# A change to a kernel

A Trainium2 kernel in raw Bass. Each change is traced through the code before it is run; then its result is given, and at the end why.

## The inputs

From the reference program:

~~~python
D_MODEL = 1024
BATCH = 1
SEQ = 256
DEPTH = 1
DEC_BATCH = 1
DEC_SEQ = 1024
PAST_LEN = 256
GRID_W = 64
ROPE_THETA = 10000.0
NORM_EPS = 1e-6
MLA_HEADS = 4
QK_NOPE = 128
QK_ROPE = 64
V_HEAD = 128
Q_LORA = 384
KV_LORA = 256
MLA_WIDTH = MLA_HEADS * V_HEAD
SSM_HEADS = 8
SSM_HEAD_DIM = 64
SSM_WIDTH = SSM_HEADS * SSM_HEAD_DIM
SSM_GROUPS = 2
D_STATE = 128
D_CONV = 3
CHUNK = 128
CONV_DIM = SSM_WIDTH + 2 * SSM_GROUPS * D_STATE
MIX_WIDTH = MLA_WIDTH + SSM_WIDTH
IN_WIDTH = Q_LORA + KV_LORA + QK_ROPE + SSM_WIDTH + CONV_DIM + 2 * SSM_HEADS
D_FF = -(-8 * D_MODEL // (3 * 256)) * 256
Q_BLOCK = 128
kernel_name = "hybrid_mla_ssd_prefix_dit_step"
_drawn_inputs = setup_inputs
def setup_inputs(seed: int = 0) -> dict:
    key = jax.random.key(seed)
    ks = iter(jax.random.split(key, 32))
    nrm = lambda shape, s=1.0: jax.random.normal(next(ks), shape, jnp.float32) * s
    gain = lambda shape: 1.0 + 0.1 * jax.random.normal(next(ks), shape, jnp.float32)
    u = jax.random.uniform(next(ks), (DEPTH, 2, SSM_HEADS), jnp.float32)
    dt0 = jnp.exp(u * (math.log(0.1) - math.log(0.001)) + math.log(0.001))
    dt_bias = dt0 + jnp.log(-jnp.expm1(-dt0))
    a_log = jnp.log(jax.random.uniform(next(ks), (DEPTH, 2, SSM_HEADS), jnp.float32, 1.0, 16.0))
    return {
        "x_prompt": nrm((BATCH, SEQ, D_MODEL)),
        "x_sample": nrm((DEC_BATCH, DEC_SEQ, D_MODEL)),
        "cache_ckv": nrm((DEC_BATCH, DEPTH, PAST_LEN, KV_LORA)),
        "cache_krope": nrm((DEC_BATCH, DEPTH, PAST_LEN, QK_ROPE)),
        "state_ssm": nrm((DEC_BATCH, DEPTH, 2, SSM_HEADS, SSM_HEAD_DIM, D_STATE), 0.1),
        "c": nrm((DEC_BATCH, D_MODEL)),
        "c_ctx": nrm((D_MODEL,)),
        "w_mod": nrm((DEPTH, D_MODEL, 6 * D_MODEL), D_MODEL ** -0.5),
        "b_mod": nrm((DEPTH, 6 * D_MODEL), 0.01),
        "g_pre_mix": gain((DEPTH, D_MODEL)),
        "g_post_mix": gain((DEPTH, D_MODEL)),
        "w_in": nrm((DEPTH, D_MODEL, IN_WIDTH), D_MODEL ** -0.5),
        "g_q": gain((DEPTH, Q_LORA)),
        "w_uq": nrm((DEPTH, Q_LORA, MLA_HEADS * (QK_NOPE + QK_ROPE)), Q_LORA ** -0.5),
        "g_kv": gain((DEPTH, KV_LORA)),
        "w_ukv": nrm((DEPTH, KV_LORA, MLA_HEADS * (QK_NOPE + V_HEAD)), KV_LORA ** -0.5),
        "conv_w": nrm((DEPTH, D_CONV, CONV_DIM), D_CONV ** -0.5),
        "conv_b": nrm((DEPTH, CONV_DIM), 0.01),
        "dt_bias": dt_bias,
        "a_log": a_log,
        "d_skip": gain((DEPTH, SSM_HEADS)),
        "g_ssm_out": gain((DEPTH, SSM_WIDTH)),
        "w_out": nrm((DEPTH, MIX_WIDTH, D_MODEL), MIX_WIDTH ** -0.5),
        "g_pre_ffn": gain((DEPTH, D_MODEL)),
        "g_post_ffn": gain((DEPTH, D_MODEL)),
        "w_gate": nrm((DEPTH, D_MODEL, D_FF), D_MODEL ** -0.5),
        "w_up": nrm((DEPTH, D_MODEL, D_FF), D_MODEL ** -0.5),
        "w_down": nrm((DEPTH, D_FF, D_MODEL), D_FF ** -0.5),
    }
def setup_inputs(seed=0):
    import zlib
    import numpy as np
    out = dict(_drawn_inputs(seed))
    spreads = {}
    factors = {'cache_ckv': 5.022,
     'cache_krope': 8.0,
     'b_mod': 3.304,
     'g_q': 8.0,
     'conv_b': 4.158,
     'd_skip': 22.349,
     'state_ssm': 53.891}
    for name, (base, spread) in spreads.items():
        noise = np.random.default_rng([zlib.crc32(name.encode()), seed]).standard_normal(out[name].shape)
        drawn = base * np.exp(spread * noise) if base else spread * noise
        out[name] = __import__('jax').numpy.asarray(drawn.astype(out[name].dtype))
    for name, factor in factors.items():
        out[name] = (out[name] * factor).astype(out[name].dtype)
    return out
~~~

## The kernel

This version passes the check below. Parts that the changes do not touch are left out, as marked.

~~~python
import itertools
from contextlib import ExitStack
import concourse.bass as bass
from concourse import mybir
P = 128
F32 = mybir.dt.float32
F32R = mybir.dt.float32r
BF16 = mybir.dt.bfloat16
ALU = mybir.AluOpType
ACT = mybir.ActivationFunctionType
AX_X = mybir.AxisListType.X
D = 1024
KD = D // P
N_LAT, N_PROMPT, N_CACHE = 1024, 256, 256
T = N_LAT + N_PROMPT
NT = T // P
NT_LAT = N_LAT // P
BLOCKS = [(0, 512), (512, 512), (1024, 256)]
# ... lines 19 to 21 left out
KQ, KKV = Q_LORA // P, KV_LORA // P
# ... lines 23 to 46 left out
N_CONST = 708
class Chain:
    def __init__(self, eng, sem):
        self.eng, self.sem, self.n = eng, sem, 0
    def mark(self, ins):
        ins.then_inc(self.sem, 1)
        self.n += 1
    def wait(self, back=0):
        self.eng.wait_ge(self.sem, self.n - back)
    def link(self, ins):
        self.mark(ins)
        self.wait()
# ... lines 59 to 87 left out
class Turn:
    def __init__(self, L, xn, banks, full, hT_hi, hT_lo, scale_col, shift_col):
        self.L, self.xn, self.banks, self.full = L, xn, banks, full
# ... lines 91 to 94 left out
    def pe(self, pe, n, normed):
        b, k = self.steps[n]
        t0, w = BLOCKS[b][0] // P, BLOCKS[b][1] // P
        if k == 0:
            pe.wait_ge(normed, t0 + w)
        if n >= 2:
            pe.wait_ge(self.modulated, n - 1)
        for i in range(w):
            mm = pe.transpose(self.banks(n)[:, i * P:(i + 1) * P], self.xn[:, t0 + i, k * P:(k + 1) * P], self.L.ident)
        mm.then_inc(self.transposed, 1)
    def act(self, act, n, scaled):
        b, k = self.steps[n]
        w, g = BLOCKS[b][1], int(BLOCKS[b][0] >= N_LAT)
        if b == 0:
            act.wait_ge(scaled, k + 1)
        act.wait_ge(self.transposed, n + 1)
        if n >= 2:
            act.wait_ge(self.h_ready, n - 1)
        act.activation(self.full[:, n % 2, :w], self.banks(n)[:, :w], ACT.Identity,
                       bias=self.s[:, k, g:g + 1], scale=self.a[:, k, g:g + 1]).then_inc(self.modulated, 1)
    def dve(self, dve, n):
        b, k = self.steps[n]
        c0, w = BLOCKS[b]
        dve.wait_ge(self.modulated, n + 1)
        dve.tensor_copy(self.hi[:, k, c0:c0 + w], self.full[:, n % 2, :w]).then_inc(self.rounded, 1)
        dve.wait_ge(self.rounded, n + 1)
        dve.tensor_tensor(self.lo[:, k, c0:c0 + w], self.full[:, n % 2, :w],
                          self.hi[:, k, c0:c0 + w].bitcast(F32), ALU.subtract).then_inc(self.h_ready, 1)
class NormStage:
    def __init__(self, L, small, xn, junk):
# ... lines 125 to 127 left out
        self.x_loaded = [L.sem(f"n1_x_loaded{i}") for i in range(8 + (NT - 8) // 2)]
        self.squared, self.meansq, self.rstd_ready, self.xn_ready = (
            L.sem(f"n1_{n}") for n in ("squared", "meansq", "rstd_ready", "xn_ready"))
# ... lines 131 to 133 left out
    def load(self, eng, tile, t):
        eng.dma_start(self.xn[:, t, :], tile).then_inc(self.x_loaded[self.group(t)], 16)
    def act_square(self, act, t):
        act.wait_ge(self.x_loaded[self.group(t)], 16 if t < 8 else 32)
        if t >= 1:
            act.wait_ge(self.squared, t)
        act.activation(self.junk, self.xn[:, t, :], ACT.Square, accum_out=self.ssq[:, t:t + 1]).then_inc(self.squared, 1)
# ... lines 141 to 144 left out
    def dve_mean(self, dve, t):
        dve.wait_ge(self.squared, t + 1)
        dve.tensor_scalar(self.ms[:, t:t + 1], self.ssq[:, t:t + 1], 1.0 / D, EPS, ALU.mult,
                          ALU.add).then_inc(self.meansq, 1)
    def dve_scale(self, dve, t):
        dve.wait_ge(self.rstd_ready, t + 1)
        dve.tensor_scalar(self.xn[:, t, :], self.xn[:, t, :], self.rstd[:, t:t + 1], None,
                          ALU.mult).then_inc(self.xn_ready, 1)
class FirstMod:
    QUARTER = P // 4
    def __init__(self, L, raw, banks, psC, rows):
        self.L, self.raw, self.banks, self.psC, self.rows = L, raw, banks, psC, rows
        self.loaded = [L.sem(f"m1_w_loaded{i}") for i in range(KD)]
        self.product, self.row_ready, self.turned, self.col_ready, self.scaled = (
            L.sem(f"m1_{n}") for n in ("product", "row_ready", "turned", "col_ready", "scaled"))
    def load(self, eng, k):
        half = KD // 2 * MOD_W
        for h in range(2):
            eng.dma_start(self.raw(k)[:, h, :], self.L.dram["w_mod"][k][:, h * half:(h + 1) * half]
                          ).then_inc(self.loaded[k], 16)
# ... lines 165 to 174 left out
    def act_row(self, act, k):
        act.wait_ge(self.product, k + 1)
        if k >= 2:
            act.wait_ge(self.turned, k - 1)
        act.activation(self.rows[:, k % 2, :], self.banks[k % 2][:, :MOD_W], ACT.Copy).then_inc(self.row_ready, 1)
# ... lines 180 to 187 left out
    def dve_col(self, dve, k):
        both = slice(k, k + KD + 1, KD)
        L = self.L
        dve.wait_ge(self.turned, k + 1)
        dve.tensor_tensor(L.mod[:, both, :], self.psC[:, 0:4].rearrange("p (s g) -> p s g", s=2),
                          across(L.cols[:, C_BMOD + k:C_BMOD + k + KD + 1:KD], 2), ALU.add).then_inc(self.col_ready, 1)
        dve.wait_ge(self.col_ready, k + 1)
        dve.scalar_tensor_tensor(L.scale1[:, k, :], L.mod[:, KD + k, :], 1.0,
                                 L.cols[:, C_GPRE + k:C_GPRE + k + 1].to_broadcast([P, 2]), ALU.add, ALU.mult
                                 ).then_inc(self.scaled, 1)
class ModStage:
    QUARTER = P // 4
    def __init__(self, L, st, tag, first, last, banks, depth, slots):
        self.L, self.first, self.last, self.banks, self.depth, self.slots = L, first, last, banks, depth, slots
# ... lines 202 to 209 left out
        self.product, self.row_ready, self.turned, self.col_ready = (
            L.sem(f"{tag}_{n}") for n in ("product", "row_ready", "turned", "col_ready"))
# ... lines 212 to 216 left out
    def load(self, eng, j):
        i = j - self.first
        r = i % self.depth
        if i >= self.depth:
            eng.wait_ge(self.product, i + 1 - self.depth)
        eng.dma_start(flat(self.ring[:, r, :, :]), self.L.dram["w_mod"][j]).then_inc(self.loaded[r], 16)
# ... lines 223 to 228 left out
        for first in (0, 4):
# ... lines 230 to 253 left out
    def dve_col(self, dve, j):
        i = j - self.first
        dve.wait_ge(self.turned, i + 1)
        if self.is_gate(j):
            n = self.n_gates(j)
            if n >= 2:
                dve.wait_ge(self.row_out[n % 2], 16 * (n // 2))
            dve.tensor_copy(self.gate[:, n % 2, :], self.psC[0:2, :MOD_W]).then_inc(self.col_ready, 1)
        else:
            dve.tensor_tensor(self.L.mod[:, 2 * j:2 * j + 2, :], self.psC[:, 0:4].rearrange("p (s g) -> p s g", s=2),
                              across(self.L.cols[:, C_BMOD + 2 * j:C_BMOD + 2 * j + 2], 2),
                              ALU.add).then_inc(self.col_ready, 1)
# ... lines 266 to 270 left out
def split3(pe, out, w_hi, w_lo, x_hi, x_lo, first, last, onto=False):
    pe.matmul(out, w_hi, x_hi, start=first, stop=False, skip_group_check=onto)
    pe.matmul(out, w_hi, x_lo, start=False, stop=False, skip_group_check=onto)
    return pe.matmul(out, w_lo, x_hi, start=False, stop=last, skip_group_check=onto)
# ... lines 275 to 279 left out
def phase_front(L):
    nc = L.nc
    L.next_phase()
    with ExitStack() as st:
        raw = L.sb(st, "win_raw", [P, 2, KD, P])
        w_hi = L.sb(st, "win_hi", [P, 2, KD, P], F32R)
        w_lo = L.sb(st, "win_lo", [P, 2, KD, P], F32R)
        conv = L.sb(st, "conv_acc", [P, T])
# ... lines 288 to 290 left out
        rope_p = L.sb(st, "rope_prompt", [P, N_PROMPT])
# ... lines 292 to 298 left out
        psP = L.ps(st, "psP", [P, 2, 3, 512])
# ... lines 300 to 313 left out
        L.rows = in_hi
        L.last_mixed, L.st_out = in_hi[:, 4:8, (NT - 1) * P:NT * P], st_in
        L.table = at("rope_table", "hT_lo", 6 * T * 4, [P, T])
        L.wq_raw = at("wq_raw", "hT_lo", 7 * T * 4, [P, KQ, 256])
        L.wk_raw = at("wk_raw", "hT_lo", 7 * T * 4 + KQ * 1024, [P, KKV, P])
        L.wv_raw = at("wv_raw", "cache_in", 4096, [P, KKV, 256])
        L.early = [L.home["hT_hi"], L.home["hT_hi"] + 4 * T * 4, L.home["hT_lo"] + 6 * T * 4, L.home["hT_lo"] + 7 * T * 4,
                   L.home["hT_lo"] + 7 * T * 4 + KQ * 1024, L.home["cache_in"] + 4096]
# ... lines 322 to 326 left out
        cb = at("cb", "m2_w_hi", 14336, [P, 2, P])
        assert L.home["hT_lo"] == L.home["hT_hi"] + KD * T * 4
        staged = at("w_mod_staged", "hT_hi", 0, [P, 2, KD, T])
        L.cond_q = at("cond_q", "m2_w_lo", 0, [P, KD, P // 4])
        first_rows = at("m1_rows", "m2_row", 0, [P, 2, MOD_W])
        first = FirstMod(L, lambda k: staged[:, :, k, 0:KD // 2 * MOD_W], (mod.psM[:, 0, :], psP[:, 0, 1, :]),
                         mod.psC, first_rows)
        norm = NormStage(L, norm_small, L.xn, at("n1_junk", "cache_turned", 0, [P, D])[:])
        def turn_bank(n):
# ... lines 336 to 343 stand in the diff
         ip_consts, squares, summed, kvn_ready, qn_ready, out_copied) = (L.sem("ip_" + n) for n in (
             "win_hi", "win_lo", "used", "act_read", "dve_read", "conv_ready", "conv_read", "dve", "act", "mod_scale",
             "c_loaded", "t_loaded", "consts", "squares", "summed", "kvn_ready", "qn_ready", "out_copied"))
        kv_stored, kr_stored, q_stored, cache_stored, out_stored = (L.own_sem("ip_" + n) for n in (
            "kv_stored", "kr_stored", "q_stored", "cache_stored", "out_stored"))
        u_loaded = [L.own_sem(f"ss_u{i}") for i in range(2)]
        mix_stored, fin_out = (L.own_sem("ss_" + n) for n in ("mix_stored", "fin_out"))
        L.w_early, L.cache_in, L.kr_in = (L.own_sem("at_" + n) for n in ("w_early", "cache_in", "kr_in"))
        L.q_in, L.kv_in = ([L.own_sem(f"at_{n}_in{b}") for b in range(3)] for n in ("q", "kv"))
        L.mix_stored, L.fin_out = mix_stored, fin_out
        (ones_set, xwf_ready, st_loaded, st_turned, sch, z_done, z_copied, x_turned, x_copied, xw_ready, s_mm,
         s_ready, cb_done, cb_read, seg_done, exp_done, off_done, off_f_read, off_b_read, w_ready, diag_done, y_ready, squared,
         rstd_ready, yn_ready, y_turned, mix_ready, sf_ready, dec_ready, fin_mm, fin_cp, consts, pch) = (
             L.sem("ss_" + n) for n in (
                 "ones", "xwf_ready", "st_loaded", "st_turned", "sch", "z_done", "z_copied", "x_turned",
                 "x_copied", "xw_ready", "s_mm", "s_ready", "cb_done", "cb_read", "seg_done", "exp_done", "off_done",
                 "off_f_read", "off_b_read", "w_ready", "diag_done", "y_ready", "squared", "rstd", "yn_ready", "y_turned", "mix_ready",
# ... lines 361 to 363 left out
        table = L.dtT
# ... lines 365 to 370 left out
        pack = conv[:].rearrange("p (i c k) -> p i c k", i=2, c=NT)
        krow = lambda c: L.const[:, c:c + 16].unsqueeze(1).to_broadcast([P, NT, 16])
# ... lines 373 to 376 left out
        U_PIECES = [(which, c) for which in range(2) for c in range(0, NT, 2)]
        U_AT = {("q", 1): ((0, 1), (), (2, 3)), ("q", 2): ((4, 5), (6, 7), (8, 9))}
        U_BY = {("q", 1): 4, ("q", 2): 10}
        (swapped, dt_copied, dt_turned, dt_pe, dt_act, dt_dve, fch, packed, pack_clear, u_turned, u_read) = (
            L.sem("dt_" + n) for n in ("swapped", "copied", "turned", "pe", "act", "dve", "feats", "packed", "clear",
# ... lines 382 to 389 left out
        midway = lambda m: MODS[number[m]][0:1] if number.get(m) in MIDWAY else ()
        after = lambda m: MODS.get(number.get(m), ())[len(midway(m)):]
        splits = lambda m: SPLIT_AT.get(number.get(m), ())
# ... lines 393 to 408 left out
        psF = psP[:].rearrange("p a b n -> p (a b) n")
        Q = psF[:, 0:4, :]
        A = [psF[:, 4, :], psF[:, 5, :], mod.psM[:, 0, :], mod.psC[:]]
        def columns(m):
            ct = number.get(m)
# ... lines 414 to 416 left out
        def until(eng, m):
            eng.wait_ge(used, m + 1)
        def bank(m):
            return psP[:, m % 2, :, :]
        @block.sync
        def _(sp):
            def load(ct):
                if ct >= 2:
                    sp.wait_ge(lo_ready, ct - 1)
                sp.dma_start(raw[:, ct % 2, :, :], L.dram["w_in"][ct]).then_inc(loaded[ct % 2], 16)
            def x_load(t):
# ... lines 428 to 446 stand in the diff
            sp.dma_start(cc[:], L.dram["cache_ckv"][0, 0].rearrange("(a p) n -> p a n", p=P)).then_inc(c_loaded, 16)
            for r in range(2):
                sp.dma_start(cr[:, :, r, :], L.dram["cache_krope"][0, 0].rearrange("(a p) n -> p a n", p=P)
                             ).then_inc(c_loaded, 16)
            mod.load(sp, MOD_EARLY)
            for ct in range(N_TILES + N_Z - 2):
                nxt = tiles[ct + 1] if ct + 1 < N_TILES else None
                for n in midway(nxt):
                    mod.load(sp, MOD_EARLY + n)
                load(ct + 2)
                for n in after(nxt):
                    if n >= 1:
                        mod.load(sp, MOD_EARLY + n)
# ... lines 460 to 465 left out
            for dst, name in ((L.table, "rope_table"), (L.wq_raw, "w_uq"), (L.wk_raw, "w_uk"), (L.wv_raw, "w_uv")):
                src = L.dram[name] if name == "rope_table" else L.dram[name][0]
                sp.dma_start(dst[:], src).then_inc(L.w_early, 16)
# ... lines 469 to 483 left out
        def _(pool):
            pool.memset(norm.neghalf, -0.5).then_inc(ip_consts, 1)
# ... lines 486 to 490 left out
            for m, (kind, i) in enumerate(SEQUENCE):
                if kind == "kv" and i == 1:
                    until(pool, place["fold", 0])
                    pool.memset(conv[:], 0.0).then_inc(pack_clear, 1)
# ... lines 495 to 537 left out
            def rstd(c):
                pool.wait_ge(squared, c + 1)
                p.link(pool.tensor_scalar(ms[:, c:c + 1], ss[:, c:c + 1], 1.0 / SW, EPS, ALU.mult, ALU.add))
# ... lines 541 to 562 left out
        def _(act):
            chain = Chain(act, ach)
            def split(ct):
                act.wait_ge(loaded[ct % 2], 16 * (ct // 2 + 1))
                if not for_tile(ct):
                    n = ct - N_TILES
                    act.wait_ge(mod.product, last_mod)
                    act.activation(flat(wz_hi[:, 2 * n:2 * n + 2, :]), flat(raw[:, ct % 2, :, :]), ACT.Copy
                                   ).then_inc(hi_ready, 1)
                    return
                if ct >= 2:
                    until(act, tiles[ct - 2])
                act.activation(w_hi[:, ct % 2, :, :], raw[:, ct % 2, :, :], ACT.Copy).then_inc(hi_ready, 1)
            def square(src, dst):
# ... lines 577 to 596 stand in the diff
                turn.act(act, n, first.scaled)
            act.wait_ge(ip_consts, 3)
            for m, (kind, i) in enumerate(SEQUENCE):
                for ct in splits(m):
                    split(ct)
                src = flat(bank(m))[:, 0:T]
                if kind == "rope":
                    until(act, m)
                    act.wait_ge(turn.h_ready, 24)
                    act.activation(conv[64:128, :], src[0:64, :], ACT.Copy).then_inc(swapped, 1)
                    act.activation(dt_raw[64:80, :], src[64:80, :], ACT.Copy).then_inc(dt_copied, 1)
                if kind == "xbc":
# ... lines 609 to 619 left out
                    act.activation(L.xbcT[:, i, :], conv[:], ACT.Silu,
# ... lines 621 to 625 left out
                if kind == "kv":
                    chain.link(act.activation(L.xbcT[:, 6 + i, :], src, ACT.Copy))
                    act.sem_inc(act_read, 1)
                    square(6 + i, i)
                elif kind == "q":
# ... lines 631 to 635 left out
                    chain.link(act.activation(L.xbcT[:, 3 + i, :], src, ACT.Copy))
# ... lines 637 to 658 left out
                elif kind == "fold":
                    act.activation(L.xbcT[:, 2, :], src, ACT.Copy).then_inc(act_read, 1)
# ... lines 661 to 675 left out
            def constants(i):
# ... lines 677 to 683 left out
                elif i == 4:
                    act.activation(identb[:], L.ident, ACT.Copy).then_inc(consts, 1)
# ... lines 686 to 688 left out
                elif i == 6:
                    for a in range(4):
                        act.activation(ddiag[:, a, :], L.ident, ACT.Copy, scale=dskip[:, a:a + 1]).then_inc(consts, 1)
# ... lines 692 to 699 left out
            def square(c):
# ... lines 701 to 703 left out
                act.activation(yn[:], yv[:, c % 2, :], ACT.Square, accum_out=ss[:, c:c + 1]).then_inc(squared, 1)
            def scale(c):
                act.wait_ge(rstd_ready, c + 1)
                act.wait_ge(squared, c + 1)
# ... lines 708 to 731 left out
        def _(dve):
            chain = Chain(dve, dch)
            def split(ct):
                dve.wait_ge(hi_ready, ct + 1)
                if not for_tile(ct):
                    n = ct - N_TILES
                    dve.wait_ge(mod.product, last_mod)
                    dve.tensor_tensor(flat(wz_lo[:, 2 * n:2 * n + 2, :]), flat(raw[:, ct % 2, :, :]),
                                      flat(wz_hi[:, 2 * n:2 * n + 2, :]).bitcast(F32), ALU.subtract
                                      ).then_inc(lo_ready, 1)
                    return
                dve.tensor_tensor(w_lo[:, ct % 2, :, :], raw[:, ct % 2, :, :],
                                  w_hi[:, ct % 2, :, :].bitcast(F32), ALU.subtract).then_inc(lo_ready, 1)
# ... lines 745 to 756 left out
            def decays():
                dve.wait_ge(dt_turned, 1)
                f.link(dve.tensor_tensor(v, in_dt(psD), row(L.cols[:, C_DB:C_DB + 16]), ALU.add))
# ... lines 760 to 763 left out
                f.mark(dve.scalar_tensor_tensor(cq, w, 1.0, e, ALU.subtract, ALU.subtract))
                f.link(dve.tensor_scalar(t3, w, 0.5, -1.5, ALU.mult, ALU.add))
                f.link(dve.tensor_tensor(cq, cq, t3, ALU.mult))
                dve.wait_ge(dt_act, 3)
                f.link(dve.tensor_tensor(lw, lw, cq, ALU.add))
                f.link(dve.scalar_tensor_tensor(dt, v, 0.0, lw, ALU.max, ALU.add))
                dve.scalar_tensor_tensor(da, dt, -1.0, row(rate[:]), ALU.mult, ALU.mult).then_inc(dt_dve, 1)
                dve.tensor_scalar(w, dt, 2.0 ** -60, None, ALU.max).then_inc(dt_dve, 1)
            def weights():
                dve.wait_ge(dt_pe, 2)
                tot, cum = in_dt(psD), in_dt(psE)
                f.mark(dve.tensor_tensor(u, cum, krow(K_SA), ALU.mult))
                f.link(dve.tensor_tensor(t3, da, krow(K_SB), ALU.mult))
                f.link(dve.tensor_tensor(u, u, t3, ALU.add))
                dve.wait_ge(dt_act, 5)
                f.mark(dve.tensor_tensor(eoff, tot, krow(K_MT), ALU.mult))
                f.link(dve.tensor_tensor(wgt, tot, krow(K_MD), ALU.mult))
                f.mark(dve.tensor_tensor(eoff, eoff, u, ALU.add))
                f.link(dve.tensor_tensor(wgt, wgt, u, ALU.subtract))
                dve.sem_inc(dt_dve, 1)
                f.link(dve.tensor_tensor(w, w, v, ALU.min))
                f.link(dve.tensor_tensor(up, u, w, ALU.subtract))
                dve.wait_ge(pack_clear, 1)
                for i, x in enumerate((u, up)):
                    f.link(dve.tensor_copy(rnd[:], x))
                    f.link(dve.tensor_copy(pack[:, i, :, 0:16], rnd[:].bitcast(F32)))
                    dve.tensor_tensor(pack[:, i, :, 32:48], x, rnd[:].bitcast(F32), ALU.subtract).then_inc(packed, 1)
                    dve.wait_ge(packed, i + 1)
                dve.wait_ge(dt_act, 7)
                f.link(dve.tensor_tensor(wgt, wgt, dt, ALU.mult))
                assert f.n == F_ALL
            def take_u(n):
                which, c = U_PIECES[n]
                dve.wait_ge(u_turned, n + 1)
                dst = (u2, L.up2)[which]
                dve.tensor_copy(dst[0:64, c * P:(c + 2) * P], (psD, psE)[n % 2][0:64, :]).then_inc(u_read, 1)
            dve.wait_ge(cond_ready, 1)
# ... lines 801 to 823 stand in the diff
                turn.dve(dve, n)
                if n in X_LATER:
                    norm.dve_scale(dve, X_LATER[n])
            dve.wait_ge(turn.h_ready, 24)
            for m, (kind, i) in enumerate(SEQUENCE):
                for n in splits(m)[:1]:
                    split(n)
                for n in midway(m):
                    mod.dve_col(dve, MOD_EARLY + columns(m)[0])
                    mod.dve_row(dve, MOD_EARLY + n)
                for n in splits(m)[1:]:
                    split(n)
                src = flat(bank(m))
                if kind == "rope":
# ... lines 838 to 847 stand in the diff
                elif kind == "cache":
                    weights()
                elif kind == "sumkv":
                    for n in U_AT["q", 1][0]:
                        take_u(n)
                    invert(m, slice(0, T // 2))
                elif kind == "q" and i >= 1:
                    if i == 1:
                        invert(m - 1, slice(T // 2, T))
                    for n in itertools.chain(*U_AT[kind, i][2 - i:]):
# ... lines 858 to 862 left out
                elif kind == "out":
                    until(dve, m)
                    dve.tensor_copy(co[:], bank(m)[:, 0, :].rearrange("p (a n) -> p a n", a=2)).then_inc(out_copied, 1)
                    dve.tensor_copy(ko[:], bank(m)[:, 1, 0:256].rearrange("p (a n) -> p a n", a=2)[:, :, 0:ROPE]
# ... lines 867 to 869 left out
                elif kind == "xbc":
# ... lines 871 to 877 left out
                    chain.link(dve.tensor_scalar(conv[:], src[:, 0:T], tap[1], None, ALU.mult))
                    for a, b in ((0, N_LAT), (N_LAT, T)):
                        chain.mark(dve.scalar_tensor_tensor(conv[:, a + 1:b], src[:, a:b - 1], tap[0],
                                                            conv[:, a + 1:b], ALU.mult, ALU.add))
                    chain.wait()
                    for a, b in ((0, N_LAT), (N_LAT, T)):
                        chain.mark(dve.scalar_tensor_tensor(conv[:, a:b - 1], src[:, a + 1:b], tap[2],
                                                            conv[:, a:b - 1], ALU.mult, ALU.add))
                    chain.wait()
# ... lines 887 to 937 left out
            def next_state(c):
                dve.wait_ge(s_mm, NS + c + 1)
                if c == NT_LAT - 1:
                    f.link(dve.memset(sf[:, 1 - c % 2, :], 0.0))
                else:
                    dve.wait_ge(dec_ready, c + 1 - (c >= NT_LAT))
                    dst = fin[:, 0, :] if c == NT - 1 else sf[:, 1 - c % 2, :]
                    f.link(dve.tensor_tensor(dst, decayed[:], A[1], ALU.add))
                dve.sem_inc(sf_ready, 1)
            weights_in_chunk(0)
            for c in range(NT):
# ... lines 949 to 957 left out
                f.link(dve.tensor_tensor(yv[:, c % 2, :], yv[:, c % 2, :], off_b[:], ALU.add))
# ... lines 959 to 962 left out
                f.link(dve.tensor_tensor(yv[:, c % 2, :], yv[:, c % 2, :], A[3], ALU.add))
# ... lines 964 to 969 left out
        def _(pe):
            def turn_u(n):
                which, c = U_PIECES[n]
                pe.wait_ge(packed, which + 1)
                pe.wait_ge(dt_dve, 5)
                if n >= 2:
                    pe.wait_ge(u_read, n - 1)
                for j in range(2):
                    mm = pe.transpose((psD, psE)[n % 2][0:64, j * P:(j + 1) * P], pack[:, which, c + j, :], L.ident)
                mm.then_inc(u_turned, 1)
            def mod_step(n):
# ... lines 981 to 1018 stand in the diff
                if m < 2:
                    continue
                dve = by_dve(SEQUENCE[m - 2])
                pe.wait_ge(dve_read if dve else act_read, reads(m - 2, dve))
                out = bank(m)
                ct = number.get(m)
                if kind == "fold":
                    pe.wait_ge(t_loaded, 32)
                    pe.wait_ge(dt_copied, 1)
                    for c in range(NT):
                        mm = pe.transpose(psD[:, c * 16:(c + 1) * 16], dt_raw[64:80, c * P:(c + 1) * P],
                                          L.const[64:80, 64:80])
                    mm.then_inc(dt_turned, 1)
                    for b, (c0, w) in enumerate(BLOCKS):
                        mm = pe.matmul(out[:, b, :w], fold_in[:], conv[:, c0:c0 + w], start=True, stop=True)
                elif kind == "cache":
                    pe.wait_ge(c_loaded, 48)
                    for k in range(2):
                        for a in range(2):
                            pe.transpose(out[:, 0, (2 * k + a) * P:(2 * k + a + 1) * P], cc[:, a, k * P:(k + 1) * P],
                                         L.ident)
                    for a in range(2):
                        mm = pe.transpose(out[:, 1, a * P:(a + 1) * P], cr[:, a, :, :], L.ident)
                    mm.then_inc(used, 1)
# ... lines 1043 to 1048 left out
                    pe.matmul(psE[:, 0:NT * 16], L.const[:, K_TRI:K_TRI + P], da.rearrange("p c h -> p (c h)"),
                              start=True, stop=True).then_inc(dt_pe, 1)
                elif kind in ("sumkv", "sumq"):
                    pe.wait_ge(ip_consts, 3)
                    pe.wait_ge(summed, 1 if kind == "sumkv" else 3)
                    for b, (c0, w) in enumerate(BLOCKS):
                        mm = pe.matmul(out[:, b, :w], L.ones[:], L.xbcT[:, 0, c0:c0 + w], start=True, stop=True)
# ... lines 1056 to 1064 left out
                else:
                    s = ct % 2
                    pe.wait_ge(lo_ready, ct + 1)
# ... lines 1068 to 1080 left out
                if kind != "cache":
                    mm.then_inc(used, 1)
# ... lines 1083 to 1100 left out
            def z_tile(i):
                c = down[i]
                if i == 0:
                    pe.wait_ge(lo_ready, N_TILES + N_Z)
# ... lines 1105 to 1216 left out
class OutProj:
# ... lines 1218 to 1220 left out
    def __init__(self, L):
        self.L = L
        at = lambda name, skip, shape, dt=F32: L.nc.alloc_sbuf_tensor_at(name, shape, dt, offset=L.o_v + skip)
        self.first, self.second = at("wo_first", 20480, [P, 11, D], F32R), at("wo_second", 71680, [P, 5, D], F32R)
# ... lines 1225 to 1228 left out
        self.hi, self.lo, self.mixS_loaded, self.mix_hi, self.mix_lo = (
            L.own_sem("op_" + n) for n in ("w_hi", "w_lo", "s0_loaded", "m0_hi", "m0_lo"))
# ... lines 1231 to 1236 left out
    def load(self, eng, k):
        n = self.ORDER.index(k)
        eng.dma_start(self.raw(k), self.L.dram["w_out"][k * P:(k + 1) * P, :]
                      ).then_inc(self.ring_loaded[n % 3] if n < self.AHEAD else self.extra_loaded, 16)
# ... lines 1241 to 1247 left out
        act.activation(self.part(k, 0), self.raw(k), ACT.Copy, scale=gain).then_inc(self.hi, 1)
# ... lines 1249 to 1261 left out
def phase_attention(L):
# ... lines 1263 to 1265 left out
    with ExitStack() as st:
# ... lines 1267 to 1279 left out
        (wl, wvl, w_hi_r, w_split, proj, drained, hi_done, score, m_ready, nm_ready, e_ready,
         pt_done, pth_ready, ptl_ready, pv, o_read, dch) = (L.sem("at_" + n) for n in (
             "wl", "wvl", "w_hi", "w_split", "proj", "drained", "hi_done", "score", "m_ready",
             "nm_ready", "e_ready", "pt_done", "pth_ready", "ptl_ready", "pv", "o_read", "dch"))
        S = flat(psS[:])
# ... lines 1285 to 1319 left out
        RING = [3, 4, 1, 0, 2]
# ... lines 1321 to 1332 left out
        def operand(kind, b):
            c0, w = stage[kind][b]
# ... lines 1335 to 1341 left out
        def _(sp):
# ... lines 1343 to 1367 left out
        def _(act):
            def split(h):
                act.wait_ge(wl, 32 * h)
                act.wait_ge(proj, n_proj(h))
                act.activation(wq_hi[:], wq_raw[:], ACT.Copy).then_inc(w_hi_r, 1)
                act.activation(wk_hi[:], wk_raw[:], ACT.Copy).then_inc(w_hi_r, 1)
                if h % 2 == 0:
                    act.wait_ge(wvl, 16 * (h // 2))
                    act.activation(wv_hi[:], wv_raw[:], ACT.Copy).then_inc(w_hi_r, 1)
            def high(h, kind):
                for b, n, i in of_kind(h, kind):
                    hi, _, w = operand(kind, b)
                    src = psS[:, RING[i % 5], :w]
                    act.wait_ge(proj, n + 1)
                    if kind == "v":
                        src = src.rearrange("p (a h v) -> p a h v", a=2, h=2)
                    act.activation(hi, src, ACT.Copy).then_inc(hi_done, 1)
# ... lines 1385 to 1404 left out
            for src, hi, _, sem, n in landed:
                act.wait_ge(sem, n)
                act.activation(hi, src, ACT.Copy).then_inc(in_hi, 1)
# ... lines 1408 to 1410 left out
            for h in range(HEADS):
# ... lines 1412 to 1448 left out
                if h == HEADS - 1:
# ... lines 1450 to 1452 left out
                    for src, hi, _ in wo.first_mixes():
                        act.activation(hi, src, ACT.Copy).then_inc(wo.mix_hi, 1)
# ... lines 1455 to 1462 left out
        def _(dve):
            c = Chain(dve, dch)
            def split(h):
                dve.wait_ge(w_hi_r, 2 * h - 1 + (h + 1) // 2)
                c.mark(dve.tensor_tensor(wq_lo[:], wq_raw[:], wq_hi[:].bitcast(F32), ALU.subtract))
                c.mark(dve.tensor_tensor(wk_lo[:], wk_raw[:], wk_hi[:].bitcast(F32), ALU.subtract))
                if h % 2 == 0:
                    dve.wait_ge(w_hi_r, 2 * h + h // 2)
                    c.mark(dve.tensor_tensor(wv_lo[:], wv_raw[:], wv_hi[:].bitcast(F32), ALU.subtract))
                c.wait()
                dve.sem_inc(w_split, 1)
            def rotate(h):
                for b, n, i in of_kind(h, "qrope"):
                    c0, w = BLOCKS[b]
# ... lines 1477 to 1479 left out
            def low(h, kind):
                for b, n, i in of_kind(h, kind):
                    hi, lo, w = operand(kind, b)
                    src = psS[:, RING[i % 5], :w]
                    dve.wait_ge(hi_done, high_index(h, i) + 1)
                    if kind == "v":
                        src = src.rearrange("p (a h v) -> p a h v", a=2, h=2)
                    if kind == "fold":
                        src, hi = src[64:128, :], lo
                    dve.tensor_tensor(lo, src, hi.bitcast(F32), ALU.subtract).then_inc(drained, 1)
# ... lines 1490 to 1511 left out
            def split_in(first, last):
                for i in range(first, last):
                    src, hi, lo = landed[i][:3]
                    dve.wait_ge(in_hi, i + 1)
                    dve.tensor_tensor(lo, src, hi.bitcast(F32), ALU.subtract).then_inc(in_lo, 1)
# ... lines 1517 to 1522 left out
            for h in range(HEADS):
# ... lines 1524 to 1560 left out
                if h == HEADS - 1:
                    for n, (src, hi, lo) in enumerate(wo.first_mixes()):
                        dve.wait_ge(wo.mix_hi, n + 1)
                        dve.tensor_tensor(lo, src, hi.bitcast(F32), ALU.subtract).then_inc(wo.mix_lo, 1)
# ... lines 1565 to 1572 left out
        def _(pe):
            def project(h, kind, only=None):
                for b, n, i in of_kind(h, kind):
# ... lines 1576 to 1587 left out
                    c0, w = stage[kind][b]
                    bank = psS[:, RING[i % 5], :]
# ... lines 1590 to 1598 left out
                    else:
                        w_hi, w_lo, x_hi, x_lo, kn = ((wk_hi, wk_lo, L.ckv_hi, L.ckv_lo, KKV) if kind == "k" else
# ... lines 1601 to 1608 left out
            def scores(u, piece):
                t = units[u][1]
                last = piece == len(pieces(u)) - 1
                late = last and not (len(pieces(u)) == 1 and u % 2 == 0)
# ... lines 1613 to 1615 left out
                if t == 0:
                    _, first, _ = of_kind(h, "q")[0]
# ... lines 1618 to 1621 left out
                if u % NT >= 1 + (not late):
                    pe.wait_ge(e_ready, u - 1 + late)
# ... lines 1624 to 1714 left out
def phase_mix_ffn(L):
# ... lines 1716 to 1790 left out
    with ExitStack() as st:
# ... lines 1792 to 1797 left out
        x_loaded = [L.sem(f"op_x_loaded{i}") for i in range(2)]
# ... lines 1799 to 1817 left out
        (h_hi, h_lo, w_hi, w_lo, t1_made, t2_made, t3_made, t4_made, dprod, ev_a, ev_d, v_made, c_done) = (
            L.sem("dn_" + n) for n in ("h_hi", "h_lo", "w_hi", "w_lo", "t1_made", "t2_made", "t3_made", "t4_made",
# ... lines 1820 to 1904 left out
        def _(sp):
# ... lines 1906 to 1909 left out
            def load_x(t):
                if t >= 2:
                    sp.wait_ge(turned, t - 1)
                sp.dma_start(xn[:, t % 2, :], x_tile(t)).then_inc(x_loaded[t % 2], 16)
# ... lines 1914 to 1966 left out
            def load_d(e):
# ... lines 1968 to 1972 left out
                if e >= HR:
                    sp.wait_ge(h_lo, e - HR + 1)
                    sp.wait_ge(w_lo, e - HR + 1)
# ... lines 1976 to 1990 left out
            def load_row(i):
                c = slice(5 * D, 6 * D)
                src = (L.gate_rows[0:1, c], L.gate_rows[1:2, c], L.dram["b_mod"][:, c], L.dram["g_post_ffn"])[i]
                dst = rows[:, i, :] if i < 2 else out[:, i - 2, :]
                sp.dma_start(dst, src.to_broadcast([P, D])).then_inc(row_loaded, 16)
# ... lines 1996 to 2014 left out
        def _(pool):
# ... lines 2016 to 2026 left out
        def _(act):
# ... lines 2028 to 2115 left out
            def highs(e):
# ... lines 2117 to 2129 left out
                act.activation(ring_w(e, 0), d_block(s)[:, f, :], ACT.Copy).then_inc(w_hi, 1)
# ... lines 2131 to 2202 left out
            def square_a(t):
                u, late = t % HT, t >= HT
# ... lines 2205 to 2209 left out
            def square_b(t):
                u, late = t % HT, t >= HT
                act.wait_ge(v_made, HT + u + 1) if late else act.wait_ge(c_done, t + 1)
# ... lines 2213 to 2237 left out
        def _(dve):
# ... lines 2239 to 2310 left out
            def add_c(dst, src, bank, c, added):
                dve.tensor_tensor(dst[:, chunk(c)], src[:, chunk(c)], bank(c), ALU.add).then_inc(added, 1)
# ... lines 2313 to 2341 left out
            def pair_sum(m, i):
                a, b = (2 * m) % 3, (2 * m + 1) % 3
                if i == 0:
# ... lines 2345 to 2350 left out
                    ins = dve.tensor_tensor(hs[0], g2[a], g2[b], ALU.add)
                elif i == 1:
                    dve.wait_ge(hs_made, 4 * m + 1)
                    ins = dve.tensor_tensor(hs[1], hs[0], g1[a], ALU.subtract)
                elif i == 2:
                    ins = dve.tensor_tensor(hs[2], g1[a], g2[a], ALU.subtract)
                else:
                    dve.wait_ge(hs_made, 4 * m + 2)
                    ins = dve.tensor_tensor(hs[3], g1[b], hs[1], ALU.subtract)
                ins.then_inc(hs_made, 1)
            def lows(e):
# ... lines 2362 to 2365 left out
                dve.wait_ge(w_hi, e + 1)
                dve.tensor_tensor(ring_w(e, 1), d_block(s)[:, f, :], ring_w(e, 0).bitcast(F32), ALU.subtract
                                  ).then_inc(w_lo, 1)
# ... lines 2369 to 2371 left out
            for t in range(NT):
# ... lines 2373 to 2383 left out
                dve.wait_ge(x_loaded[s], 16 * (t // 2 + 1))
# ... lines 2385 to 2463 left out
            def weight_sum(s, f):
# ... lines 2465 to 2467 left out
                elif s == 3:
                    dve.wait_ge(t1_made, f + 1)
                    dve.tensor_tensor(b12[:, f, :], b22[:, f, :], b12[:, f, :], ALU.subtract).then_inc(t3_made, 1)
                    dve.wait_ge(w_lo, 3 * FH + f + 1)
# ... lines 2472 to 2475 left out
            def add(s, u):
                bank = d_bank(HT * s + u)
                dve.wait_ge(dprod, tile_done(s, u))
                if s == 1:
                    dve.wait_ge(ev_a, u + 1)
                    dve.tensor_tensor(acc_d[:, u, :], acc_a[:, u, :], bank, ALU.add).then_inc(ev_d, 1)
                elif s == 6:
# ... lines 2483 to 2485 left out
                    dve.tensor_tensor(acc_a[:, u, :], acc_a[:, u, :], bank, ALU.add).then_inc(c_done, 1)
                else:
                    if s == 5:
                        dve.wait_ge(v_made, u + 1)
                    dve.tensor_tensor(acc_a[:, u, :], acc_a[:, u, :], bank, ALU.add).then_inc(ev_d, 1)
# ... lines 2491 to 2514 left out
            scaled = []
            def by_row(t, i):
                u, late, g = t % HT, t >= HT, int(t >= NT_LAT)
# ... lines 2518 to 2527 left out
            def finish(t):
                dve.wait_ge(rs_r, t + 1)
                dve.wait_ge(fi_yt, max(i + 1 for i, x in enumerate(scaled) if x == t))
# ... lines 2531 to 2568 left out
        def _(pe):
            def turn(t):
# ... lines 2571 to 2683 left out
            for e in range(NE - LATE):
                s, f = divmod(e, FH)
                pe.wait_ge(h_lo, e + 1)
                pe.wait_ge(w_lo, e + 1)
# ... lines 2688 to 2691 left out
            for u in range(HT):
                for e in range(NE - LATE, NE):
                    if u == 0:
                        pe.wait_ge(h_lo, e + 1)
                        pe.wait_ge(w_lo, e + 1)
                    mm = down(e, u, FH - 1)
                mm.then_inc(dprod, 1)
def hybrid_layer_kernel(nc, dram, outs):
    with ExitStack() as stack:
        L = Layer(nc, dram, outs)
        sb = L.sb
        L.const = sb(stack, "const", [P, N_CONST])
        L.ident = L.const[:, K_ID:K_ID + P]
        L.fold = L.const[:, K_FOLD:K_FOLD + P]
        L.cols = sb(stack, "cols", [P, N_COLS])
        L.mod = sb(stack, "mod", [P, 6 * KD, 2])
        L.scale1, L.scale2 = (sb(stack, f"scale{i}", [P, KD, 2]) for i in (1, 2))
        L.y1 = nc.dram_tensor("y1_scratch", (NT, P, D), F32, kind="Internal").ap()
        L.mixS = nc.dram_tensor("ssm_mix_scratch", (NT, P, SW), F32, kind="Internal").ap()
        L.u_s = nc.dram_tensor("u_scratch", (2, 16, T), F32, kind="Internal").ap()
        L.q_s = nc.dram_tensor("q_scratch", (KQ, P, T), F32, kind="Internal").ap()
        L.kv_s = nc.dram_tensor("kv_scratch", (KKV, P, NKEY), F32, kind="Internal").ap()
        L.kr_s = nc.dram_tensor("kr_scratch", (P, NKEY), F32, kind="Internal").ap()
        L.hv = nc.dram_tensor("hid_variants", (7, FH, P, TH), F32, kind="Internal").ap()
        L.gate_rows = nc.dram_tensor("gate_rows", (2, 6 * D), F32, kind="Internal").ap()
# ... lines 2717 to 2754 left out
def shape_constants(np):
    const = np.zeros((P, N_CONST), np.float32)
# ... lines 2757 to 2773 left out
    table = np.zeros((P, T), np.float32)
# ... lines 2775 to 2782 left out
def kernel(**inputs):
# ... lines 2784 to 2787 left out
    const, table = shape_constants(np)
# ... lines 2789 to 2835 left out
    for name, v in dram_arrays.items():
        arrays[f"in_{name}"] = np.ascontiguousarray(v)
        dram[name] = nc.dram_tensor(f"in_{name}", v.shape, F32, kind="ExternalInput").ap()
# ... lines 2839 to 2842 left out
~~~

## The check

Each version is built for the chip and then run in the instruction-level simulator with its race detector on. The run must end, and the outputs must be finite and agree with the reference within bounds. A version can fail by a data race, a semaphore race, a deadlock, NaN or inf, wrong values, a read of memory that it has not written, or a refusal by the build. The simulator fills memory that was never written with NaN and refuses most reads of bytes that still belong to an earlier tile.

## Change 1, to the kernel above

~~~diff
--- before.py
+++ after.py
@@ -336,8 +336,9 @@
             return (psP[:, 0, 2, :], psP[:, 1, 2, :])[n % 2] if n < 2 * KD else (mod.psM[:, 0, :], mod.psC[:])[n % 2]
         turn = Turn(L, L.xn, turn_bank, conv[:, 0:1024].rearrange("p (a n) -> p a n", a=2), L.hT_hi, L.hT_lo, L.scale1,
                     L.mod[:, 0:KD, :])
-        X_IN = {4: 4, 5: 5, 6: 6, 7: 7}
-        X_LATER = {8: 8, 9: 9}
+        X_LATER = {9: 8, 10: 9}
+        LAG = 5
+        BESIDE = {13: (8,), 14: (9,), 15: (10,), 18: (11,)}
         cond_loaded, const_loaded, cond_ready = (L.sem(n) for n in ("cond_loaded", "const_loaded", "cond_ready"))
         loaded = [L.sem(f"win_loaded{i}") for i in range(2)]
         (hi_ready, lo_ready, used, act_read, dve_read, conv_ready, conv_read, dch, ach, mod_done, c_loaded, t_loaded,
@@ -428,19 +429,17 @@
                 norm.load(sp, L.dram["x_sample"][t * P:(t + 1) * P, :] if t < NT_LAT else
                           L.dram["x_prompt"][(t - NT_LAT) * P:(t - NT_LAT + 1) * P, :], t)
             sp.dma_start(cond[:], L.dram["cond"]).then_inc(cond_loaded, 16)
-            first.load(sp, 0)
             sp.dma_start(L.cols[:], L.dram["cols"]).then_inc(const_loaded, 16)
             sp.dma_start(L.const[:], L.dram["const"]).then_inc(const_loaded, 16)
             for t in range(4):
                 x_load(t)
-            for k in range(1, KD):
+            for k in range(KD):
                 first.load(sp, k)
-                if k == 1:
+                if k == 0:
                     load(0)
+                elif k == 2:
                     load(1)
-                if k in X_IN:
-                    x_load(X_IN[k])
-            for t in range(8, NT):
+            for t in range(4, NT):
                 x_load(t)
             sp.dma_start(table[:], L.dram["rope_table_in"]).then_inc(t_loaded, 16)
             sp.dma_start(fold_in[:], L.dram["fold_in"]).then_inc(t_loaded, 16)
@@ -577,20 +576,19 @@
                 act.activation(L.xbcT[:, dst, :], L.xbcT[:, src, :], ACT.Square).then_inc(squares, 1)
             act.wait_ge(cond_loaded, 16)
             act.activation(scond[:], cond[:], ACT.Silu).then_inc(cond_ready, 1)
-            first.act_row(act, 0)
             for t in range(4):
                 norm.act_square(act, t)
-            turn.act(act, 0, first.scaled)
-            first.act_row(act, 1)
-            split(0)
-            for k in range(2, KD + 1):
-                turn.act(act, k - 1, first.scaled)
+            for k in range(KD):
+                first.act_row(act, k)
+                if k == 0:
+                    split(0)
+                elif k == KD - 1:
+                    norm.act_square(act, 4)
+                turn.act(act, k, first.scaled)
                 if k == 2:
                     split(1)
-                if k < KD:
-                    first.act_row(act, k)
-                if k in X_IN:
-                    norm.act_square(act, X_IN[k])
+            for t in range(5, 8):
+                norm.act_square(act, t)
             for n in range(KD, 3 * KD):
                 if n in X_LATER:
                     norm.act_square(act, X_LATER[n])
@@ -801,23 +799,24 @@
             dve.tensor_copy(L.cond_q[:].rearrange("p k (g r) -> p (k g) r", g=2), across(scond[:], P // 8)
                             ).then_inc(cond_ready, 1)
             norm.dve_mean(dve, 0)
-            dve.wait_ge(const_loaded, 32)
-            first.dve_col(dve, 0)
             for t in range(1, 4):
                 norm.dve_mean(dve, t)
                 norm.dve_scale(dve, t - 1)
             norm.dve_scale(dve, 3)
-            turn.dve(dve, 0)
-            split(0)
-            for k in range(2, KD + 1):
-                first.dve_col(dve, k - 1)
-                turn.dve(dve, k - 1)
+            dve.wait_ge(const_loaded, 32)
+            for k in range(KD):
+                first.dve_col(dve, k)
+                if k == 0:
+                    split(0)
+                elif k == KD - 1:
+                    norm.dve_mean(dve, 4)
+                turn.dve(dve, k)
                 if k == 2:
                     split(1)
-                if k - 1 in X_IN:
-                    norm.dve_scale(dve, X_IN[k - 1])
-                if k in X_IN:
-                    norm.dve_mean(dve, X_IN[k])
+            for t in range(5, 8):
+                norm.dve_scale(dve, t - 1)
+                norm.dve_mean(dve, t)
+            norm.dve_scale(dve, 7)
             for n in range(KD, 3 * KD):
                 if n in X_LATER:
                     norm.dve_mean(dve, X_LATER[n])
@@ -838,10 +837,10 @@
                     dve.wait_ge(t_loaded, 32)
                     until(dve, m)
                     dve.wait_ge(swapped, 1)
+                    chain.mark(dve.tensor_tensor(conv[0:64, :], src[0:64, 0:T], table[0:64, :], ALU.mult))
+                    chain.mark(dve.tensor_tensor(conv[64:128, :], conv[64:128, :], table[64:128, :], ALU.mult))
                     dve.wait_ge(dt_copied, 1)
-                    chain.mark(dve.tensor_copy(rope_p[:], src[:, N_LAT:T]))
-                    chain.mark(dve.tensor_tensor(conv[0:64, :], src[0:64, 0:T], table[0:64, :], ALU.mult))
-                    chain.link(dve.tensor_tensor(conv[64:128, :], conv[64:128, :], table[64:128, :], ALU.mult))
+                    chain.link(dve.tensor_copy(rope_p[:], src[:, N_LAT:T]))
                     dve.sem_inc(dve_read, 1)
                 elif kind == "fold":
                     decays()
@@ -981,38 +980,66 @@
                 if n >= 1:
                     mod.pe_turn(pe, MOD_EARLY + n - 1)
                 mod.pe_product(pe, MOD_EARLY + n)
-            def first_tiles(n, which):
+            def first_tile(m, n):
                 b, k = turn.steps[n]
                 c0, w = BLOCKS[b]
                 pe.wait_ge(turn.h_ready, n + 1)
                 if n == 0:
-                    pe.wait_ge(lo_ready, which[-1] + 1)
+                    pe.wait_ge(lo_ready, m + 1)
                 if n == KD:
                     pe.wait_ge(first.row_ready, KD)
                 if n == 2 * KD:
                     pe.wait_ge(turn.modulated, 2 * KD)
-                for m in which:
-                    mm = split3(pe, bank(m)[:, b, :w], w_hi[:, m, k, :], w_lo[:, m, k, :], L.hT_hi[:, k, c0:c0 + w],
-                                L.hT_lo[:, k, c0:c0 + w], k == 0, k == KD - 1)
-                    if n == 3 * KD - 1:
-                        mm.then_inc(used, 1)
+                mm = split3(pe, bank(m)[:, b, :w], w_hi[:, m, k, :], w_lo[:, m, k, :], L.hT_hi[:, k, c0:c0 + w],
+                            L.hT_lo[:, k, c0:c0 + w], k == 0, k == KD - 1)
+                if n == 3 * KD - 1:
+                    mm.then_inc(used, 1)
+            def idle_turns(n):
+                for _ in range(n):
+                    pe.matmul(psP[:, 1, 1, :], L.ident, L.const[:, 0:512], start=True, stop=True)
+            pe.wait_ge(const_loaded, 32)
+            idle_turns(2)
+            pe.wait_ge(norm.x_loaded[1], 16)
+            idle_turns(1)
+            pe.wait_ge(norm.x_loaded[3], 16)
+            idle_turns(1)
+            pe.wait_ge(norm.squared, 4)
+            idle_turns(1)
             pe.wait_ge(cond_ready, 2)
             first.pe_product(pe, 0)
             pe.wait_ge(const_loaded, 32)
+            turn.pe(pe, 0, norm.xn_ready)
             first.pe_turn(pe, 0)
-            turn.pe(pe, 0, norm.xn_ready)
+            turn.pe(pe, 1, norm.xn_ready)
+            pe.wait_ge(first.scaled, 1)
+            idle_turns(1)
             for k in range(1, KD):
                 first.pe_product(pe, k)
-                turn.pe(pe, k, norm.xn_ready)
                 if k >= 2:
-                    first_tiles(k - 2, (0, 1))
+                    turn.pe(pe, k, norm.xn_ready)
+                    first_tile(0, k - 2)
+                if k >= LAG:
+                    first_tile(1, k - LAG)
                 first.pe_turn(pe, k)
-            for n in range(KD, 3 * KD + 2):
+            first_tile(0, KD - 2)
+            first_tile(1, KD - LAG)
+            first_tile(1, KD - LAG + 1)
+            first_tile(0, KD - 1)
+            first_tile(1, KD - LAG + 2)
+            turn.pe(pe, KD, norm.xn_ready)
+            first_tile(1, KD - LAG + 3)
+            turn.pe(pe, KD + 1, norm.xn_ready)
+            first_tile(1, KD - LAG + 4)
+            for n in range(KD + 2, 3 * KD + 2):
                 if n == 2 * KD:
                     pe.wait_ge(first.col_ready, KD)
                 if n < 3 * KD:
                     turn.pe(pe, n, norm.xn_ready)
-                first_tiles(n - 2, (0, 1))
+                first_tile(0, n - 2)
+                for late in BESIDE.get(n, ()):
+                    first_tile(1, late)
+            for n in range(KD + 4, 3 * KD):
+                first_tile(1, n)
             pe.wait_ge(turn.modulated, 3 * KD)
             mod_step(0)
             for m, (kind, i) in enumerate(SEQUENCE):
~~~

### Trace

1. The diff, in order.
 - Front constants: `X_IN` goes; `X_LATER = {9: 8, 10: 9}`, `LAG = 5` and `BESIDE` appear.
 - SP: the order of w_mod, w_in and x loads changes (`m1_w_loaded`, `win_loaded`, `n1_x_loaded`).
 - ACT: squares 0..3, then rows, splits and turns in one loop, then squares 5..7.
 - DVE: the matching order; `const_loaded` is awaited later.
 - DVE rope: the `rope_p` copy moves behind the two products, and `dt_copied` is awaited later.
 - PE: `first_tiles` becomes `first_tile(m, n)`, `idle_turns` writes `psP[:, 1, 1, :]`, and tile 1 lags tile 0.

2. SP. It issues cond, cols, const, x0..3, then w_mod 0..7 with `load(0)` after k=0 and `load(1)` after k=2, then x4..9. `load` waits only for `ct >= 2`, and no printed wait holds the other loads in this stretch, so no compute order can stall them. Each x tile below 8 has its own semaphore at 16. Tiles 8 and 9 share one, and `act_square` waits for 32, the full count of both. The Trainium skill warns that an intermediate DMA count proves nothing; `const_loaded` is always awaited at 32, the sum of cols and const.

3. `idle_turns` legality. The operands are `L.ident` [128,128] and `L.const[:, 0:512]`, both fp32 in SBUF. `N_CONST = 708`, so 512 columns exist, and the whole tensor is loaded before `pe.wait_ge(const_loaded, 32)` passes. The output is 512 fp32, exactly one bank. Who else uses `psP[:, 1, 1, :]`? Turn banks are (0,2), (1,2), then psM and psC; row banks are psM and (0,1). Only tile 1, block 1 uses (1,1), beginning at `first_tile(1, 8)` with `k == 0`, hence start=True. That is later on the same engine, and the skill says PSUM writes of matmuls land in issue order and that start clears the bits and overwrites. Nobody reads the idle result.

4. Waits before product 0. `norm.x_loaded[1]` and `[3]` are met by DMA alone. `norm.squared >= 4` is met by ACT squares 0..3, which need loads plus their own prior square. `cond_ready` 2 needs ACT's Silu and DVE's copy, both ahead of those loops. None depends on PE, so no cycle.

5. First PE trip. Product 0; `turn.pe(0)` needs `xn_ready >= 4`. DVE does scales 0..3 before `dve_col(0)`, so this does not require `pe_turn(0)`. ACT then meets `act_row(0)` by product 1. PE issues `pe_turn(0)`, then `turn.pe(1)` (no modulated wait as n < 2). Could `first.scaled >= 1` hang? DVE's `dve_col(0)` needs `turned >= 1`, already issued, and `const_loaded`. It closes.

6. k=1: product 1, then `pe_turn(1)`, whose body is left out. ACT is at split(0), `turn.act(0)` (scaled 1, transposed 1), then `act_row(1)` (product 2). DVE split(0) waits `hi_ready 1`, given by ACT split(0), which sits before `turn.act(0)`; both engines agree in order. Then `turn.dve(0)` gives h_ready 1. Row 1 follows and `dve_col(1)` waits `turned 2`.

7. k=2: product 2; `turn.pe(2)` needs modulated 1; `first_tile(0, 0)` needs h_ready 1 and `lo_ready >= 1`. ACT: `turn.act(1)` uses scaled 2 and transposed 2, both already provided by PE, then `act_row(2)` with turned >= 1. `turn.act(2)` needs scaled 3, from `pe_turn(2)`, which needs row 2, issued before it. Does PE need modulated 3 before that? No: `turn.pe(3)` asks for 2.

8. Middle, k=5: `turn.pe(5)` needs modulated 4; `first_tile(0, 3)` h_ready 4; `first_tile(1, 0)` h_ready 1 and `lo_ready >= 2`. ACT split(1) and DVE split(1) come after turn 2, before row 3, so tile 1's weights are ready. `pe_turn(5)` then follows. At k=7 ACT does row 7, square 4, turn 7; DVE does col 7, mean 4, turn 7. Square 4 needs a DMA only, and mean 4 needs squared 5. No circle.

9. Coverage. Tile 0: n=0..5 in the loop, 6, 7, then n-2 = 8..23. Tile 1: 0,1,2 in the loop; 3,4,5,6,7 after; `BESIDE` gives 8,9,10,11; the last loop gives 12..23. Each index appears once and in k order per block. `used` is incremented for tile 0 at n=23 in the loop and then for tile 1 in the last loop, matching m=0 then m=1.

10. Block 1. `turn.pe(8)` needs `xn_ready 8`. ACT squares 5..7 precede turn 8, and DVE scales 4..7 precede turn 8. Before that PE passes `first_tile(0, 7)` needing h_ready 8, which comes from turn 7. `turn.pe(9)` asks modulated 8. It closes. For tiles 8 and 9, square and mean run at n=9 and 10, far before `turn.pe(16)` asks for `xn_ready 10`; scale follows in the same DVE trips.

11. Bank reuse. `first_tile(0, 8)` overwrites row bank (0,1) and waits `row_ready 8`. It runs in trip n=10, ahead of `turn.pe(16)` on psM, so psM's row reads are also complete. `turn.pe(17)` on psC follows `col_ready 8`. `first_tile(0, 16)` enters (0,2) and waits `modulated 16`; tile 1 at 16 repeats that for (1,2). No turn below 16 remains then.

12. Staged w_mod shares `hT_hi`/`hT_lo`. `turn.dve(k)` overwrites row k of both. It waits modulated k+1, from ACT behind scaled k+1, behind turned, behind row_ready, behind product k+1. So PE's read is ordered before the write. The `full` slots keep `h_ready >= n-1` on ACT.

13. Hidden `pe_product` and `pe_turn`: could a left-out wait have leaned on the old order? Product k (k >= 2) follows `pe_turn(k-1)` in both versions. For psC reuse, old `first_tiles(k-2)` gave h_ready k-1, and new `first_tile(0, k-2)` gives the same bound. At k=1 the old order had no such wait, and the new one adds `first.scaled >= 1`. Nothing is weakened.

14. Rope. Is there a bank conflict between ACT's copy of `src[64:80, :]` and DVE's product on `src[0:64]`? The skill states collisions are per bank × 32-partition quadrant; partitions 64-79 lie in quadrant 2 and DVE reads quadrants 0 and 1. ACT's other read, `src[0:64]`, is covered by `swapped`. The second product reads only SBUF. The full-height `rope_p` read still follows `dt_copied`. `chain.link` waits for all three increments before `dve_read`, so fold's inputs are complete. `rope_p` has its own allocation, so the swap changes no value.

15. Forecast. Arithmetic and accumulation order per bank are unchanged, and every reordered wait has a supplier ahead of it. The riskiest new access is the idle write to `psP[:, 1, 1, :]`; it is closed by the later start=True of `first_tile(1, 8)` on the same queue and by no reader in between. A clean pass is expected.

Verdict before the run: it passes the check (chance of passing: 92 in 100).

### Result

The version passed the check. It also gave the right result on a Trainium2 chip.

## Why change 1 passed

A near version failed with a data race:

~~~text
PsumBankConflict: PSUM bank conflict (core 0): Activation READ(psP) and the earlier DVE READ(psP) both use PSUM bank 2, partitions 0-31, and nothing orders them: the earlier instruction is DVE instruction #89 and engine Activation is only synchronized with DVE instructions through #87.
Prior Instruction I-1067 : DVE TensorTensor out=[dt.float32@conv_acc_set:[[1280, 64], [1, 1280]]] in=[dt.float32@psP_set:[[3072, 64], [1, 1280]], dt.float32@dtT_set:[[1280, 64], [1, 1280]]] op=AluOpType.mult  update:S[ip_dve]++1
[cut]
~~~

From that version to this one:

~~~diff
--- before.py
+++ after.py
@@ -837,9 +837,9 @@
                     dve.wait_ge(t_loaded, 32)
                     until(dve, m)
-                    chain.mark(dve.tensor_copy(rope_p[:], src[:, N_LAT:T]))
+                    dve.wait_ge(swapped, 1)
                     chain.mark(dve.tensor_tensor(conv[0:64, :], src[0:64, 0:T], table[0:64, :], ALU.mult))
-                    dve.wait_ge(swapped, 1)
-                    chain.link(dve.tensor_tensor(conv[64:128, :], conv[64:128, :], table[64:128, :], ALU.mult))
+                    chain.mark(dve.tensor_tensor(conv[64:128, :], conv[64:128, :], table[64:128, :], ALU.mult))
                     dve.wait_ge(dt_copied, 1)
+                    chain.link(dve.tensor_copy(rope_p[:], src[:, N_LAT:T]))
                     dve.sem_inc(dve_read, 1)
                 elif kind == "fold":
~~~

The easiest place to break is the `rope` step. There, ACT and DVE both read the PSUM bank set of `bank(m)`. ACT copies `src[0:64, :]` (marking `swapped`), then `src[64:80, :]` (marking `dt_copied`).

The Trainium skill's PSUM page states the rule: two engines may not access the same bank × 32-partition quadrant at once, reads against reads included.

The change lets the first DVE product run before `dt_copied`. `dve.wait_ge(swapped, 1)` still stands ahead of it, so ACT's read of partitions 0-63 is finished. ACT's remaining read, partitions 64-79, lies in the third quadrant, while the product reads only the first two. The second product reads SBUF. The full-height `rope_p` copy comes after `dve.wait_ge(dt_copied, 1)`. The closing `chain.link` precedes `dve_read`.

The near version issued the copy and the `conv[0:64, :]` product before `dve.wait_ge(swapped, 1)`. Its message names that product (I-1067, into `conv_acc`) against an Activation read of bank 2, partitions 0-31. The ACT instruction is cut off; it is likely the `src[0:64, :]` copy, since the `dt_raw` copy starts at partition 64. The earlier passing code waited for both semaphores first.

The trace in hindsight. The forecast was right, and step 14 decided it: it separates the ACT and DVE reads by quadrant and by `swapped`, which is the rule the near run reports.

Step 3 is false in "Only tile 1, block 1 uses (1,1)": `psF[:, 4, :]`, the first entry of `A`, is that same bank (1·3+1 = 4), and later odd `m` use it through `bank(m)`. Those uses come later, so the closing survives.

Step 7 is false in "both already provided by PE": `scaled` is incremented by DVE in `first.dve_col`; PE gives only `transposed`.

Step 8 is false in "Square 4 needs a DMA only": `act_square` also waits for `squared` to reach `t`, here 4. ACT's own squares 0..3 give that earlier in the same queue, so nothing changes.

Steps 6 and 13 rested on the left-out bodies of `pe_product` and `pe_turn`; the simulator pass settles that nothing there raced or deadlocked in the checked run.

To carry over. When a wait is moved past a PSUM read shared with another engine, list each engine's partitions by bank and 32-partition quadrant, reads included, and check that every read sharing a quadrant is still behind its semaphore.
